# A change to a kernel

A Trainium2 kernel in Tile for eight cores. Each change is traced through the code before it is run; then its result is given, and at the end why.

## The inputs

From the reference program:

~~~python
D_MODEL = 1024
BATCH = 1
SEQ = 1024
DEPTH = 1
CHUNK = 64
CONV_WIDTH = 512
CONV_GROUPS = 8
CONV_TAPS = 3
N_HEADS = 8
HEAD_DIM = 64
ATTN_WIDTH = N_HEADS * HEAD_DIM
D_FF = 4 * D_MODEL
Q_BLOCK = 128
N_MOD = 6
EPS = 1e-6
IN_COLS = 3 * CONV_WIDTH + 3 * ATTN_WIDTH + 2 * D_MODEL
kernel_name = "hybrid_shortconv_stickbreaking_block"
_drawn_inputs = setup_float32
def setup_float32(seed: int = 0) -> dict:
    key = jax.random.key(0)
    ks = jax.random.split(key, 16)
    f32 = jnp.float32
    L, D = DEPTH, D_MODEL
    def nrm(k, shape, fan_in):
        return jax.random.normal(k, shape, f32) * (fan_in ** -0.5)
    def gain(k):
        return 1.0 + 0.05 * jax.random.normal(k, (L, D), f32)
    return {
        "x": jax.random.normal(ks[0], (BATCH, SEQ, D), f32),
        "c": jax.random.normal(ks[1], (BATCH, D), f32),
        "w_ada": nrm(ks[2], (L, D, N_MOD * D), D) * 0.5,
        "b_ada": 0.01 * jax.random.normal(ks[3], (L, N_MOD * D), f32),
        "g_pre_mix": gain(ks[4]),
        "g_post_mix": gain(ks[5]),
        "g_pre_mlp": gain(ks[6]),
        "g_post_mlp": gain(ks[7]),
        "w_in": nrm(ks[8], (L, D, IN_COLS), D),
        "conv_w": nrm(ks[9], (L, CONV_TAPS, CONV_WIDTH), CONV_TAPS),
        "w_proj_conv": nrm(ks[10], (L, CONV_WIDTH, D), CONV_WIDTH),
        "w_proj_attn": nrm(ks[11], (L, ATTN_WIDTH, D), ATTN_WIDTH),
        "w_out": nrm(ks[12], (L, D, D), D),
        "w_mlp_in": nrm(ks[13], (L, D, D_FF), D),
        "w_mlp_out": nrm(ks[14], (L, D_FF, D), D_FF),
    }
def setup_float32(seed=0):
    import zlib
    import numpy as np
    out = dict(_drawn_inputs(seed))
    spreads = {}
    factors = {'b_ada': 3.55, 'g_post_mlp': 2.777}
    for name, (base, spread) in spreads.items():
        noise = np.random.default_rng([zlib.crc32(name.encode()), seed]).standard_normal(out[name].shape)
        drawn = base * np.exp(spread * noise) if base else spread * noise
        out[name] = __import__('jax').numpy.asarray(drawn.astype(out[name].dtype))
    for name, factor in factors.items():
        out[name] = (out[name] * factor).astype(out[name].dtype)
    return out
def setup_inputs():
    return {k: jnp.asarray(v).astype(jnp.bfloat16) for k, v in setup_float32(0).items()}
~~~

## The kernel

This version passes the check below. Lines that stand in the diff are not repeated here, as marked.

~~~python
from contextlib import ExitStack
import numpy as np
from concourse import mybir, bass
import concourse.tile as tile
from concourse.libnrt import PhysicalAddress, get_dma_mask_from_physical, logical_to_physical_core_id
ACT = mybir.ActivationFunctionType
ALU = mybir.AluOpType
AX = mybir.AxisListType
BF = mybir.dt.bfloat16
F32 = mybir.dt.float32
ET = mybir.EngineType
G8 = [list(range(8))]
SH = ("core_a", "core_b", "hbm")
EPS = 1e-6
NEG = 30000.0
def input_shard_spec():
    return {
        "x": (None, SH, None),
        "w_ada": (None, SH, None),
        "c": (None, SH),
        "conv_w": (None, None, SH),
    }
def _consts():
    j = np.arange(128)[:, None]
    m = np.arange(128)[None, :]
    ident = (j == m).astype(np.float32)
    ntri = -(j >= m).astype(np.float32)
    nones = -np.ones((128, 128), np.float32)
    mask = np.where(j >= m, -NEG, 0.0).astype(np.float32)
    return np.concatenate([ident, ntri, nones, mask], axis=1).astype(mybir.dt.np(BF))
def _parity():
    r = np.arange(8)[:, None] % 2
    return np.repeat(r, 128, axis=1).astype(np.float32).astype(mybir.dt.np(BF))
def kernel(tc, ins, outs):
    nc = tc.nc
    x_in = ins["x"][0]
    out = outs[0][0]
    pid = nc.partition_id()
    es = ExitStack()
    with es:
        sb = es.enter_context(tc.sbuf_pool(name="sb", bufs=1))
        ps = es.enter_context(tc.psum_pool(name="ps", bufs=1))
        es1 = ExitStack()
# ... lines 44 to 54 stand in the diff
        nc.sync.dma_start(out=xr[:], in_=x_in)
        cT = small("cT", 1, BF)
        nc.scalar.dma_start(out=cT[:], in_=ins["c"][:, :].rearrange("b p -> p b"))
        wada = s1.tile([128, 6144], BF, name="wada")
        wa_in = ins["w_ada"][0]
        nc.scalar.dma_start(out=wada[:, 0:2048], in_=wa_in[:, 0:2048])
        cst = sb.tile([128, 512], BF, name="cst")
        ctab = nc.inline_tensor(_consts(), name="consts_tab")
        ptab = nc.inline_tensor(_parity(), name="parity_tab")
        nc.sync.dma_start(out=cst[:], in_=ctab[:])
        ident = cst[:, 0:128]
        ntri = cst[:, 128:256]
        nones = cst[:, 256:384]
        maskb = cst[:, 384:512]
        prm = s1.tile([128, 128], BF, name="prm")
        nc.vector.memset(prm[:], 0.0)
        prm2 = s1.tile([128, 128], BF, name="prm2")
# ... lines 72 to 79 stand in the diff
        wcol(4)
# ... lines 81 to 87 stand in the diff
            tc.add_manual_dep(d.ins, inst.ins.name, mybir.DependencyInfo(mybir.DependencyClass.Sync, mybir.DependencyReason.DATA), reason=why)
        def bulk(dst, src):
            d = nc.sync.dma_start(out=dst, in_=src)
            while gates:
                after(d, gates.pop(), "gate")
            if len(chain) >= 2:
                after(d, chain[-2], "throttle")
            chain.append(d)
        mhalf = small("mhalf")
        nc.gpsimd.memset(mhalf[:], -0.5)
        def rsqrt(r, m):
            e = sb.tile([128, 1], F32, name="rse", tag="rse", bufs=4)
            nc.gpsimd.tensor_scalar(e[:], m[:], EPS, None, ALU.add)
            nc.gpsimd.tensor_tensor(r[:], e[:], mhalf[:], ALU.pow)
        mgA = sb.tile([128, 8, 16], F32, name="mgA")
        mgB = sb.tile([128, 8, 32], F32, name="mgB")
        hTa = s1.tile([128, 8, 4, 128], BF, name="hTa")
        hTb = s1.tile([128, 8, 4, 128], BF, name="hTb")
        tG = sb.tile([128, 8, 2, 128], BF, name="tG")
        Ec = sb.tile([128, 8, 128], BF, name="Ec")
        Ea = sb.tile([128, 8, 128], BF, name="Ea")
        junk = s1.tile([128, 1024], BF, name="junk")
        ssx = small("ssx")
        nc.scalar.activation(junk[:], xr[:], ACT.Square, scale=1.0 / 32.0, accum_out=ssx[:])
        rsx = small("rsx")
        rsqrt(rsx, ssx)
# ... lines 114 to 120 stand in the diff
        for j in range(16):
            nc.tensor.matmul(mpA[:, j:j + 1], lhsT=wada[:, j * 128:(j + 1) * 128], rhs=cT[:], start=True, stop=True)
        xp = tp_tile("xp")
        xT = s1.tile([128, 8, 128], BF, name="xT")
        for k in range(8):
            nc.tensor.transpose(xp[:, k, :], xh[:, k * 128:(k + 1) * 128], ident)
        nc.vector.tensor_copy(xT[:, 0:4, :], xp[:, 0:4, :])
        nc.scalar.copy(xT[:, 4:8, :], xp[:, 4:8, :])
        msA = small("msA", 16)
        nc.vector.tensor_copy(msA[:], mpA[:, 0:16])
        prmT_ps = mm_tile("prmT_ps")
        nc.tensor.matmul(prmT_ps[:, 0:128], lhsT=prm[:], rhs=ident, start=True, stop=True)
        prmT = small("prmT", 128)
        nc.vector.tensor_copy(prmT[:], prmT_ps[:, 0:128])
        cs = ExitStack()
        cc = cs.enter_context(tc.collective(replica_groups=G8, shared_outs=[mgA[:], hTa[:], hTb[:], mgB[:], tG[:], Ec[:], Ea[:]], sems=7))
        sA, sXa, sXb, sB, sC, sAt, sG = cc.sems
        iA = cc.remote_dma_broadcast_einops(mgA[:], msA[:], remote_sem=sA, repeat="R p f -> S p R f")
        iXa = cc.remote_dma_broadcast_einops(hTa[:].rearrange("p r k t -> p r (k t)"), xT[:, 0:4, :].rearrange("p k t -> p (k t)"), remote_sem=sXa, repeat="R p f -> S p R f")
        iXb = cc.remote_dma_broadcast_einops(hTb[:].rearrange("p r k t -> p r (k t)"), xT[:, 4:8, :].rearrange("p k t -> p (k t)"), remote_sem=sXb, repeat="R p f -> S p R f")
        hold()
        cc.wait_inc(sA, iA, acquire=[mgA[:]])
        keep_warm(12)
        def mod_sum(mg, lo, n, nm):
            md = small("md" + nm, n)
            nc.vector.tensor_reduce(md[:], mg[:].rearrange("p r j -> p j r"), axis=AX.X, op=ALU.add)
            nc.vector.tensor_tensor(md[:], md[:], prmT[:, lo:lo + n], ALU.add)
            return md
        md1 = mod_sum(mgA, 0, 16, "a")
        gs1 = small("gs1", 8)
        nc.vector.scalar_tensor_tensor(gs1[:], md1[:, 8:16], 1.0, prmT[:, 48:56], ALU.add, ALU.mult)
        sh1 = small("sh1", 8, BF)
        nc.vector.tensor_copy(sh1[:], md1[:, 0:8])
        cc.wait_inc(sXa, iXa, acquire=[hTa[:]])
        cc.wait_inc(sXb, iXb, acquire=[hTb[:]])
        wt = s1.tile([128, 8, 640], BF, name="wt")
        def wscale(k, lo, hi, act=False):
            if act:
                nc.scalar.activation(wt[:, k, lo:hi], wraw[:, k, lo:hi], ACT.Copy, scale=gs1[:, k:k + 1])
            else:
# ... lines 161 to 166 stand in the diff
        nc.sync.dma_start(out=prm2[0:8, :], in_=ins["g_pre_mlp"][0].rearrange("(j p) -> j p", p=128))
        nc.sync.dma_start(out=prm2[8:16, :], in_=ins["g_post_mix"][0].rearrange("(j p) -> j p", p=128))
        nc.sync.dma_start(out=prm2[16:24, :], in_=ins["g_post_mlp"][0].rearrange("(j p) -> j p", p=128))
        for i in range(2):
            nc.sync.dma_start(out=prm2[32:35, 64 * i:64 * i + 64], in_=ins["conv_w"][0])
        nc.sync.dma_start(out=prm2[36:37, :], in_=ptab[bass.ds(pid, 1), :])
        bulk(wada[:, 2048:4096], wa_in[:, 2048:4096])
        bulk(wada[:, 4096:6144], wa_in[:, 4096:6144])
        wpc = sb.tile([128, 4, 1024], BF, name="wpc")
        wpa = sb.tile([128, 4, 1024], BF, name="wpa")
        wo = sb.tile([128, 8, 1024], BF, name="wo")
        for dst, nm in ((wpc, "w_proj_conv"), (wpa, "w_proj_attn")):
            for h in range(2):
                bulk(dst[:, 2 * h:2 * h + 2, :], ins[nm][0][256 * h:256 * (h + 1), :].rearrange("(s p) n -> p s n", p=128))
        for h in range(4):
            bulk(wo[:, 2 * h:2 * h + 2, :], ins["w_out"][0][256 * h:256 * (h + 1), :].rearrange("(k p) n -> p k n", p=128))
        w1 = ins["w_mlp_in"][0]
        w2 = ins["w_mlp_out"][0]
        NG = 8
        wis, wos = [], []
        def load_group(g, pool, bufs):
            a = pool.tile([128, 8, 512], BF, name="wi", tag="w8", bufs=bufs)
            b = pool.tile([128, 4, 1024], BF, name="wmo", tag="w8", bufs=bufs)
            for h in range(2):
                bulk(a[:, 4 * h:4 * h + 4, :], w1[512 * h:512 * (h + 1), g * 512:(g + 1) * 512].rearrange("(k p) n -> p k n", p=128))
            for h in range(2):
                bulk(b[:, 2 * h:2 * h + 2, :], w2[g * 512 + 256 * h:g * 512 + 256 * (h + 1), :].rearrange("(k p) n -> p k n", p=128))
            wis.append(a)
            wos.append(b)
        load_group(0, sb, 4)
        load_group(1, sb, 4)
        pb = mm_tile("pb")
        bias = small("bias", 5)
        bq = small("bq")
        bg = small("bg", 2)
        def biasmm(gs):
            for g in gs:
                for k in range(8):
                    nc.tensor.matmul(pb[:, g:g + 1], lhsT=wraw[:, k, g * 128:(g + 1) * 128], rhs=sh1[:, k:k + 1], start=(k == 0), stop=(k == 7))
            nc.vector.tensor_copy(bias[:, gs[0]:gs[-1] + 1], pb[:, gs[0]:gs[-1] + 1])
        def hx(k, c):
            t = hTa if k < 4 else hTb
            return t[:, 4 * c:4 * c + 4, k % 4, :]
        def proj(p, g, c, ks):
            for k in ks:
                nc.tensor.matmul(p[:], lhsT=wt[:, k, g * 128:(g + 1) * 128], rhs=hx(k, c), start=(k == 0), stop=(k == 7))
        qT = s1.tile([64, 1024], BF, name="qT")
        kT = s1.tile([64, 1024], BF, name="kT")
        vT = s1.tile([128, 1024], BF, name="vT")
        vN = s1.tile([128, 8, 128], BF, name="vN")
        bS = s1.tile([128, 512], BF, name="bS")
        uS = s1.tile([128, 1024], BF, name="uS")
# ... lines 219 to 243 stand in the diff
        m_even = small("m_even")
# ... lines 245 to 321 stand in the diff
            for lo, gcol, sc in ((0, 8, 0.5), (24, 16, 1.0)):
                v = small("v%d" % gcol, 8)
                nc.vector.scalar_tensor_tensor(v[:], md2[:, lo:lo + 8], sc, prmT2[:, gcol:gcol + 8], ALU.mult, ALU.mult)
                D = s1.tile([128, 8, 128], BF, name="D", tag="D", bufs=2)
                for j in range(8):
# ... lines 327 to 333 stand in the diff
                p = mm_tile("pv")
# ... lines 335 to 386 stand in the diff
        Ea2 = sb.tile([128, 4, 128], BF, name="Ea2")
        for e2, e in ((Ec2, Ec), (Ea2, Ea)):
            ev = e[:].rearrange("p (s two) f -> p s two f", two=2)
            nc.vector.tensor_tensor(e2[:], ev[:, :, 0, :], ev[:, :, 1, :], ALU.add)
        r1 = bvec(Ds[0], "1")
        r2 = bvec(Ds[1], "2")
        sh2 = mods[0][:, 8:16]
        es1.close()
        s2 = es.enter_context(tc.sbuf_pool(name="s2", bufs=1, reuse_waits="tile"))
# ... lines 396 to 402 stand in the diff
            return p
        m1 = s2.tile([128, 2, 512], BF, name="m1")
        m2 = s2.tile([128, 2, 512], BF, name="m2")
        mT = s2.tile([128, 8, 128], BF, name="mT")
        pyc = [ymm(Ec2, wpc, h) for h in range(2)]
        pya = [ymm(Ea2, wpa, h) for h in range(2)]
        def r3(ap):
            return ap.rearrange("p (k t) -> p k t", k=4)
        def gate(h, i):
            return tG[:, 4 * i + 2 * h:4 * i + 2 * h + 2, :, :].rearrange("p r j t -> p (r j) t")
        for h in range(2):
            nc.vector.scalar_tensor_tensor(r3(m1[:, h, :]), gate(h, 0), 1.0, r3(pyc[h][:]), ALU.add, ALU.mult)
        for h in range(2):
# ... lines 416 to 422 stand in the diff
                    nc.tensor.matmul(pm[h][:], lhsT=mT[:, k, :], rhs=wo[:, k, H[h]], start=(k == 0), stop=(k == 7))
        um = s2.tile([128, 1024], F32, name="um", tag="um")
        x1 = s2.tile([128, 1024], F32, name="x1")
        jk2 = s2.tile([128, 512], BF, name="jk2")
# ... lines 427 to 470 stand in the diff
            rl = s2.tile([128, 512], BF, name="rl", tag="rl", bufs=2)
            nc.scalar.activation(rl[:], p[:], ACT.Relu)
            f = s2.tile([128, 512], BF, name="ff", tag="ff", bufs=2)
            nc.vector.tensor_tensor(f[:], rl[:], rl[:], ALU.mult)
            ffs.append(f)
        def mlp_out(g):
            for j in range(4):
                for h in range(2):
                    nc.tensor.matmul(pf[h][:], lhsT=ffs[g][:, j * 128:(j + 1) * 128], rhs=wos[g][:, j, H[h]], start=(g == 0 and j == 0), stop=(g == NG - 1 and j == 3))
        mlp_in(0)
        for g in range(1, NG):
            if g == 2:
                load_group(7, sb, 4)
            mlp_in(g)
            mlp_out(g - 1)
        mlp_out(NG - 1)
        uf = s2.tile([128, 1024], F32, name="uf", tag="um")
        res = s2.tile([128, 1024], BF, name="res")
        for h in range(2):
            nc.vector.tensor_tensor(uf[:, H[h]], pf[h][:], r2[:, H[h]], ALU.mult)
        sqf = small("sqf", 2)
        for h in range(2):
            nc.scalar.activation(jk[:], pf[h][:], ACT.Square, scale=1.0 / 32.0, accum_out=sqf[:, h:h + 1])
        fin = [sb.tile([128, 8, 512], BF, name="fin", tag="w8", bufs=4) for _ in range(2)]
        cf = es.enter_context(tc.collective(replica_groups=G8, shared_outs=[fin[0][:], fin[1][:]], sems=2))
        rf = small("rf")
        sf = small("sf")
        nc.gpsimd.tensor_scalar(sf[:], sqf[:, 0:1], sqf[:, 1:2], EPS, ALU.add, ALU.add)
        nc.gpsimd.tensor_tensor(rf[:], sf[:], mhalf[:], ALU.pow)
        outr = out.rearrange("(r p) f -> p r f", p=128)
        for h in range(2):
            nc.vector.scalar_tensor_tensor(res[:, H[h]], uf[:, H[h]], rf[:], x1[:, H[h]], ALU.mult, ALU.add)
            nc.sync.dma_start(out=outr[:, 0, H[h]], in_=res[:, H[h]])
        for arm in tc.SwitchCoreId([ET.Pool, ET.SP], n=256):
            me = arm.logical % 8
            base = arm.logical - me
            root = logical_to_physical_core_id(base, arm.pa.node_id, trn_type="TRN2")
            tgt = PhysicalAddress.from_phys(root)
            mask = get_dma_mask_from_physical(arm.pa.phys, tgt.phys)
            if me == 0:
                cf.wait_entry_barrier(synchronizes=[fin[0][:], fin[1][:]])
                inc = sum(bin(get_dma_mask_from_physical(logical_to_physical_core_id(base + r, arm.pa.node_id, trn_type="TRN2"), tgt.phys)).count("1") for r in range(1, 8))
                for h in range(2):
                    cf.wait_inc(cf.sems[h], inc, acquire=[fin[h][:]])
                    nc.sync.dma_start(out=outr[:, 1:8, H[h]], in_=fin[h][:, 1:8, :])
            else:
                for h in range(2):
                    cf.remote_dma(fin[h][:, me, :], res[:, H[h]], remote_sem=cf.sems[h], pid=tgt.pnc, routing_id=tgt.rid, dma_engine_mask=mask)
~~~

## The check

Each version is built for the chip and then run in the instruction-level simulator with its race detector on. The run must end, and the outputs must be finite and agree with the reference within bounds. A version can fail by a data race, a semaphore race, a deadlock, NaN or inf, wrong values, a read of memory that it has not written, or a refusal by the build. The simulator fills memory that was never written with NaN and refuses most reads of bytes that still belong to an earlier tile. Tile gives a tile its slot at its first write; tiles of one tag take their slots in the order in which the code first writes them, while other ready work may be reordered; a deadlock over slots is found when the kernel is built.

## Change 1, to the kernel above

~~~diff
--- before.py
+++ after.py
@@ -44,11 +44,13 @@
         s1 = es1.enter_context(tc.sbuf_pool(name="s1", bufs=1))
         es.enter_context(tc.manual_schedule(engines={ET.PE, ET.Activation, ET.DVE, ET.Pool, ET.SP}))
         def mm_tile(name):
-            return ps.tile([128, 512], F32, name=name, tag="mm", bufs=5)
+            return ps.tile([128, 512], F32, name=name, tag="mm", bufs=2)
+        def zz_tile(name):
+            return ps.tile([128, 512], F32, name=name, tag="zz", bufs=4)
         def tp_tile(name):
             return ps.tile([128, 8, 128], BF, name=name, tag="tp", bufs=1)
         def acc_tile(name):
-            return ps.tile([128, 512], F32, name=name, tag="acc", bufs=2)
+            return ps.tile([128, 512], F32, name=name, tag="acc", bufs=1)
         def small(name, n=1, dt=F32):
             return sb.tile([128, n], dt, name=name)
         xr = sb.tile([128, 1024], BF, name="xr")
@@ -72,8 +74,11 @@
         nc.vector.memset(prm2[:], 0.0)
         w_in = ins["w_in"][0]
         wraw = s1.tile([128, 8, 640], BF, name="wraw")
+        gates = []
         def wcol(s):
-            nc.sync.dma_start(out=wraw[:, :, 64 * s:64 * s + 64], in_=w_in[:, bass.ds(pid * 64 + 512 * s, 64)].rearrange("(k p) n -> p k n", p=128))
+            d = nc.sync.dma_start(out=wraw[:, :, 64 * s:64 * s + 64], in_=w_in[:, bass.ds(pid * 64 + 512 * s, 64)].rearrange("(k p) n -> p k n", p=128))
+            while gates:
+                after(d, gates.pop(), "gate")
         wcol(3)
         nc.sync.dma_start(out=prm[0:48, :], in_=ins["b_ada"][0].rearrange("(j p) -> j p", p=128))
         nc.sync.dma_start(out=prm[48:56, :], in_=ins["g_pre_mix"][0].rearrange("(j p) -> j p", p=128))
@@ -81,7 +86,6 @@
         wcol(2)
         wcol(5)
         chain = []
-        gates = []
         def hold():
             gates.append(nc.gpsimd.nop())
         def after(d, inst, why):
@@ -114,7 +118,7 @@
         xh = s1.tile([128, 1024], BF, name="xh")
         nc.vector.tensor_scalar(xh[:], xr[:], rsx[:], None, ALU.mult)
         def keep_warm(n, w=512):
-            warm = mm_tile("warm")
+            warm = acc_tile("warm")
             for _ in range(n):
                 nc.tensor.matmul(warm[:, 0:w], lhsT=ident, rhs=cst[:, 0:w], start=True, stop=True)
         mpA = mm_tile("mpA")
@@ -161,6 +165,8 @@
                 nc.vector.tensor_scalar(wt[:, k, lo:hi], wraw[:, k, lo:hi], gs1[:, k:k + 1], None, ALU.mult)
         for k in range(8):
             wscale(k, 128, 384, act=(k % 4 == 2))
+        dsp = small("dsp")
+        nc.scalar.activation(dsp[:], mhalf[:], ACT.Softplus)
         wcol(0)
         wcol(1)
         nc.sync.dma_start(out=wraw[:, :, 384:640], in_=w_in[:, bass.ds(pid * 256 + 3072, 256)].rearrange("(k p) n -> p k n", p=128))
@@ -219,25 +225,30 @@
         vc = s1.tile([128, 514], BF, name="vc")
         nc.vector.memset(vc[0:64, 0:2], 0.0)
         H = [slice(0, 512), slice(512, 1024)]
-        p1 = [mm_tile("p1"), None]
-        p2 = [mm_tile("p2"), None]
+        p1 = [None, None]
+        p2 = [None, None]
         for c in range(2):
-            if c:
-                p1[1], p2[1] = acc_tile("p1"), acc_tile("p2")
+            p1[c], p2[c] = zz_tile("p1"), zz_tile("p2")
             proj(p1[c], 1, c, range(0, 4))
             proj(p2[c], 2, c, range(0, 4))
         biasmm([1, 2])
         nc.vector.tensor_scalar(bq[:], bias[:, 1:2], 0.125, None, ALU.mult)
+        def u_evac(c):
+            nc.vector.tensor_scalar(uS[64:128, H[c]], p1[c][0:64, :], bias[0:64, 1:2], None, ALU.add)
+        def v_evac(c):
+            nc.vector.tensor_scalar(vT[64:128, H[c]], p2[c][64:128, :], bias[64:128, 2:3], None, ALU.add)
         for c in range(2):
             proj(p1[c], 1, c, range(4, 8))
             nc.scalar.activation(qT[:, H[c]], p1[c][64:128, :], ACT.Identity, bias=bq[64:128, :], scale=0.125)
             proj(p2[c], 2, c, range(4, 8))
             nc.vector.tensor_scalar(kT[:, H[c]], p2[c][0:64, :], bias[0:64, 2:3], None, ALU.add)
+            if c == 0:
+                u_evac(0)
+                v_evac(0)
+        u_evac(1)
+        v_evac(1)
         prmT2_ps = tp_tile("prmT2_ps")
         nc.tensor.transpose(prmT2_ps[:, 0, :], prm2[:], ident)
-        for c in range(2):
-            nc.vector.tensor_scalar(vT[64:128, H[c]], p2[c][64:128, :], bias[64:128, 2:3], None, ALU.add)
-            nc.vector.tensor_scalar(uS[64:128, H[c]], p1[c][0:64, :], bias[0:64, 1:2], None, ALU.add)
         prmT2 = small("prmT2", 128)
         nc.vector.tensor_copy(prmT2[:], prmT2_ps[:, 0, :])
         m_odd = prmT2[:, 36:37]
@@ -245,77 +256,77 @@
         nc.vector.tensor_scalar(m_even[:], m_odd, -1.0, 1.0, ALU.mult, ALU.add)
         for k in range(8):
             wscale(k, 0, 128)
-        biasmm([0])
-        sp = {}
-        def qlo(i, c):
-            return max(0, 128 * (i - 4 * c))
-        def zmm(p, i, c, first_only):
-            lo = qlo(i, c)
-            diag = i >= 4 * c
-            nc.tensor.matmul(p[:, lo:512], lhsT=kT[:, i * 128:(i + 1) * 128], rhs=qT[:, c * 512 + lo:(c + 1) * 512], start=True, stop=first_only and not diag)
-            if diag:
-                nc.tensor.matmul(p[:, lo:lo + 128], lhsT=ident, rhs=maskb, start=False, stop=first_only)
-        Ss = {}
-        def softplus(i, c):
-            p = mm_tile("pz")
-            zmm(p, i, c, True)
-            lo = qlo(i, c)
-            s = s1.tile([128, 512], BF, name="sp", tag="sp", bufs=12)
-            nc.scalar.activation(s[:, lo:512], p[:, lo:512], ACT.Softplus)
-            sp[i, c] = s
-        def running(i, c):
-            last = 4 * c + 3
-            if i == last - 1:
-                Ss[i, c] = sp[last, c]
-            elif i < last - 1:
-                S = s1.tile([128, 512], BF, name="S", tag="S", bufs=10)
-                lo, lo2 = qlo(i + 1, c), qlo(i + 2, c)
-                if lo2 > lo:
-                    nc.vector.tensor_copy(S[:, lo:lo2], sp[i + 1, c][:, lo:lo2])
-                nc.vector.tensor_tensor(S[:, lo2:512], Ss[i + 1, c][:, lo2:512], sp[i + 1, c][:, lo2:512], ALU.add)
-                Ss[i, c] = S
-        for i in (3, 2, 1, 0):
-            softplus(i, 0)
-            running(i, 0)
-        vp = tp_tile("vp")
-        for t in range(8):
-            nc.tensor.transpose(vp[:, t, 0:64], vT[64:128, t * 128:(t + 1) * 128], ident[64:128, 64:128])
-        nc.vector.tensor_scalar(vN[:, :, 0:64], vp[:, :, 0:64], m_even[:], None, ALU.mult)
-        nc.vector.tensor_scalar(vN[:, :, 64:128], vp[:, :, 0:64], m_odd, None, ALU.mult)
-        p0 = [None, None]
-        for c in range(2):
-            p0[c] = acc_tile("p0")
-            for n, i in enumerate((7, 6, 5, 4) if c == 0 else (3, 2, 1, 0)):
-                softplus(i, 1)
-                proj(p0[c], 0, c, range(2 * n, 2 * n + 2))
-                running(i, 1)
-            P = slice(64 * c, 64 * c + 64)
-            nc.vector.scalar_tensor_tensor(vc[P, 2:514], p0[c][64:128, :], bias[64:128, 0:1], uS[64:128, H[c]], ALU.add, ALU.mult)
-            nc.vector.tensor_scalar(bS[P, :], p0[c][0:64, :], bias[0:64, 0:1], None, ALU.add)
-        mpB = mm_tile("mpB")
-        for j in range(32):
-            nc.tensor.matmul(mpB[:, j:j + 1], lhsT=wada[:, (16 + j) * 128:(17 + j) * 128], rhs=cT[:], start=True, stop=True)
-        msB = small("msB", 32)
-        nc.vector.tensor_copy(msB[:], mpB[:, 0:32])
-        iB = cc.remote_dma_broadcast_einops(mgB[:], msB[:], remote_sem=sB, repeat="R p f -> S p R f")
-        nc.vector.tensor_copy(vc[64:128, 0:2], vc[0:64, 512:514])
-        ya = s1.tile([128, 512], BF, name="ya")
-        yb = s1.tile([128, 512], BF, name="yb")
-        nc.vector.tensor_scalar(ya[:], vc[:, 2:514], prmT2[:, 34:35], None, ALU.mult)
-        nc.vector.scalar_tensor_tensor(yb[:], vc[:, 1:513], prmT2[:, 33:34], ya[:], ALU.mult, ALU.add)
-        nc.vector.scalar_tensor_tensor(ya[:], vc[:, 0:512], prmT2[:, 32:33], yb[:], ALU.mult, ALU.add)
-        nc.vector.tensor_tensor(yb[:], ya[:], bS[:], ALU.mult)
-        oC = s1.tile([128, 1024], BF, name="oC")
-        for c in range(2):
-            P = slice(64 * c, 64 * c + 64)
-            nc.vector.tensor_scalar(oC[0:64, H[c]], yb[P, :], m_even[P, :], None, ALU.mult)
-            nc.vector.tensor_scalar(oC[64:128, H[c]], yb[P, :], m_odd[P, :], None, ALU.mult)
-        iC = cc.remote_dma_broadcast_einops(Ec[:], oC[:].rearrange("p (s f) -> p s f", s=8), remote_sem=sC, rearrange="R p S f -> S p R f")
-        cc.wait_inc(sB, iB, acquire=[mgB[:]])
         ones = small("ones", 128, BF)
         nc.vector.memset(ones[:], 1.0)
+        oC = s1.tile([128, 1024], BF, name="oC")
+        tg = s1.tile([128, 8, 2, 128], BF, name="tg")
+        msB = small("msB", 32)
+        incs = {}
+        tanhs = []
+        phase = {"exp": False}
+        def f_vp():
+            vp = tp_tile("vp")
+            for t in range(8):
+                nc.tensor.transpose(vp[:, t, 0:64], vT[64:128, t * 128:(t + 1) * 128], ident[64:128, 64:128])
+            nc.vector.tensor_scalar(vN[:, :, 0:64], vp[:, :, 0:64], m_even[:], None, ALU.mult)
+            nc.vector.tensor_scalar(vN[:, :, 64:128], vp[:, :, 0:64], m_odd, None, ALU.mult)
+        def f_modb():
+            mpB = mm_tile("mpB")
+            for j in range(32):
+                nc.tensor.matmul(mpB[:, j:j + 1], lhsT=wada[:, (16 + j) * 128:(17 + j) * 128], rhs=cT[:], start=True, stop=True)
+            nc.vector.tensor_copy(msB[:], mpB[:, 0:32])
+            incs["B"] = cc.remote_dma_broadcast_einops(mgB[:], msB[:], remote_sem=sB, repeat="R p f -> S p R f")
+            cc.wait_inc(sB, incs["B"], acquire=[mgB[:]])
+        p0 = [None, None]
+        def f_p0(c, n):
+            def run():
+                if n == 0:
+                    p0[c] = mm_tile("p0")
+                proj(p0[c], 0, c, range(2 * n, 2 * n + 2))
+                if n == 3:
+                    P = slice(64 * c, 64 * c + 64)
+                    nc.vector.scalar_tensor_tensor(vc[P, 2:514], p0[c][64:128, :], bias[64:128, 0:1], uS[64:128, H[c]], ALU.add, ALU.mult)
+                    nc.vector.tensor_scalar(bS[P, :], p0[c][0:64, :], bias[0:64, 0:1], None, ALU.add)
+                    if c == 1:
+                        conv_taps()
+            return run
+        def conv_taps():
+            nc.vector.tensor_copy(vc[64:128, 0:2], vc[0:64, 512:514])
+            ya = s1.tile([128, 512], BF, name="ya")
+            yb = s1.tile([128, 512], BF, name="yb")
+            nc.vector.tensor_scalar(ya[:], vc[:, 2:514], prmT2[:, 34:35], None, ALU.mult)
+            nc.vector.scalar_tensor_tensor(yb[:], vc[:, 1:513], prmT2[:, 33:34], ya[:], ALU.mult, ALU.add)
+            nc.vector.scalar_tensor_tensor(ya[:], vc[:, 0:512], prmT2[:, 32:33], yb[:], ALU.mult, ALU.add)
+            nc.vector.tensor_tensor(yb[:], ya[:], bS[:], ALU.mult)
+            for c in range(2):
+                P = slice(64 * c, 64 * c + 64)
+                nc.vector.tensor_scalar(oC[0:64, H[c]], yb[P, :], m_even[P, :], None, ALU.mult)
+                nc.vector.tensor_scalar(oC[64:128, H[c]], yb[P, :], m_odd[P, :], None, ALU.mult)
+            incs["C"] = cc.remote_dma_broadcast_einops(Ec[:], oC[:].rearrange("p (s f) -> p s f", s=8), remote_sem=sC, rearrange="R p S f -> S p R f")
+        def f_wg():
+            biasmm([3, 4])
+            nc.vector.tensor_scalar(bg[:], bias[:, 3:5], 0.5, None, ALU.mult)
+            for k in range(8):
+                wscale(k, 384, 640)
+        pgs = {}
+        def f_pg(c, i, n):
+            def run():
+                if n == 0:
+                    pgs[c, i] = mm_tile("pg")
+                proj(pgs[c, i], 3 + i, c, range(2 * n, 2 * n + 2))
+                if n == 3:
+                    tanhs.append((c, i))
+                    if phase["exp"]:
+                        flush_tanh()
+            return run
+        def flush_tanh():
+            while tanhs:
+                c, i = tanhs.pop(0)
+                nc.scalar.activation(tg[:, 4 * c:4 * c + 4, i, :], pgs[c, i][:].rearrange("p (s t) -> p s t", s=4), ACT.Tanh, bias=bg[:, i:i + 1], scale=0.5)
         Ds = []
+        mods = []
         gs2 = small("gs2", 8)
+        vcol2 = small("vcol2", 8)
         def modvecs():
             md2 = mod_sum(mgB, 16, 32, "b")
             nc.vector.scalar_tensor_tensor(gs2[:], md2[:, 16:24], 1.0, prmT2[:, 0:8], ALU.add, ALU.mult)
@@ -327,7 +338,6 @@
                     nc.vector.tensor_scalar(D[:, j, :], ident, v[:, j:j + 1], None, ALU.mult)
                 Ds.append(D)
             mods.append(md2)
-        mods = []
         def bvec(D, nm):
             r = sb.tile([128, 1024], F32, name="r" + nm)
             for h in range(2):
@@ -335,52 +345,99 @@
                 nc.tensor.matmul(p[:], lhsT=ones[:], rhs=D[:, 4 * h:4 * h + 4, :].rearrange("p a b -> p (a b)"), start=True, stop=True)
                 nc.vector.tensor_copy(r[:, H[h]], p[:])
             return r
-        for k in range(8):
-            wscale(k, 384, 640)
+        fillers = [f_vp, lambda: biasmm([0])] + [f_p0(c, n) for c in range(2) for n in range(4)]
+        fillers += [f_modb, f_wg]
+        fillers += [f_pg(c, i, n) for c in range(2) for i in range(2) for n in range(4)]
+        def fill(n):
+            for _ in range(n):
+                if fillers:
+                    fillers.pop(0)()
+        sp, Ss, zs, ats, po = {}, {}, {}, {}, {}
         oS = s1.tile([128, 1024], BF, name="oS")
-        po = {}
-        pend = []
-        def av(a, i, c):
+        zcol = small("zcol", 128, BF)
+        nc.vector.memset(zcol[:], 0.0)
+        def qlo(i, c):
+            return max(0, 128 * (i - 4 * c))
+        def zt(i, c):
+            p = zz_tile("pz")
             lo = qlo(i, c)
-            nc.tensor.matmul(po[c][:, lo:512], lhsT=vN[:, i, :], rhs=a[:, lo:512], start=(i == 0), stop=(i == 4 * c + 3))
-            if i == 4 * c + 3:
-                nc.vector.tensor_copy(oS[:, H[c]], po[c][:])
-        def block2(i, c):
+            diag = i >= 4 * c
+            nc.tensor.matmul(p[:, lo:512], lhsT=kT[:, i * 128:(i + 1) * 128], rhs=qT[:, c * 512 + lo:(c + 1) * 512], start=True, stop=not diag)
+            if diag:
+                nc.tensor.matmul(p[:, lo:lo + 128], lhsT=ident, rhs=maskb, start=False, stop=True)
+            s = s1.tile([128, 512], BF, name="sp", tag="sp", bufs=8)
+            nc.scalar.activation(s[:, lo:512], p[:, lo:512], ACT.Softplus)
+            zs[i, c], sp[i, c] = p, s
             last = 4 * c + 3
+            if i == last - 1:
+                Ss[i, c] = sp[last, c]
+            elif i < last - 1:
+                S = s1.tile([128, 512], BF, name="S", tag="S", bufs=6)
+                l1, l2 = qlo(i + 1, c), qlo(i + 2, c)
+                if l2 > l1:
+                    nc.vector.tensor_copy(S[:, l1:l2], sp[i + 1, c][:, l1:l2])
+                nc.vector.tensor_tensor(S[:, l2:512], Ss[i + 1, c][:, l2:512], sp[i + 1, c][:, l2:512], ALU.add)
+                Ss[i, c] = S
+        def tri(i, c):
+            p = zs[i, c]
             lo = qlo(i, c)
-            if i == 0:
-                po[c] = acc_tile("po")
-            p = mm_tile("pc")
-            zmm(p, i, c, False)
-            nc.tensor.matmul(p[:, lo:512], lhsT=ntri, rhs=sp[i, c][:, lo:512], start=False, stop=(i == last))
+            last = 4 * c + 3
+            nc.tensor.matmul(p[:, lo:512], lhsT=ntri, rhs=sp[i, c][:, lo:512], start=False, stop=(i == last), skip_group_check=True)
             if i < last:
                 l1 = qlo(i + 1, c)
-                nc.tensor.matmul(p[:, l1:512], lhsT=nones, rhs=Ss[i, c][:, l1:512], start=False, stop=True)
+                nc.tensor.matmul(p[:, l1:512], lhsT=nones, rhs=Ss[i, c][:, l1:512], start=False, stop=True, skip_group_check=True)
             a = s1.tile([128, 512], BF, name="aT", tag="aT", bufs=4)
             nc.scalar.activation(a[:, lo:512], p[:, lo:512], ACT.Exp)
-            pend.append((a, i, c))
-            if len(pend) > 2:
-                av(*pend.pop(0))
-        for c in range(2):
-            for i in range(4 * c + 4):
-                block2(i, c)
-                if c == 1 and i == 1:
-                    modvecs()
-        biasmm([3, 4])
-        nc.vector.tensor_scalar(bg[:], bias[:, 3:5], 0.5, None, ALU.mult)
-        for args in pend:
-            av(*args)
+            ats[i, c] = a
+        def av(i, c):
+            lo = qlo(i, c)
+            if i == 4 * c + 3:
+                po[c] = acc_tile("po")
+                nc.tensor.matmul(po[c][:], lhsT=zcol[:], rhs=cst[:], start=True, stop=False)
+            nc.tensor.matmul(po[c][:, lo:512], lhsT=vN[:, i, :], rhs=ats[i, c][:, lo:512], start=False, stop=(i == 0))
+            if i == 0:
+                nc.vector.tensor_copy(oS[:, H[c]], po[c][:])
+        P1 = [(i, 0) for i in (3, 2, 1, 0)]
+        P2 = [(i, 1) for i in (7, 6, 5, 4)]
+        P3 = [(i, 1) for i in (3, 2, 1, 0)]
+        for t in P1:
+            zt(*t)
+        fill(4)
+        for t in P1:
+            tri(*t)
+        phase["exp"] = True
+        fill(6)
+        phase["exp"] = False
+        for t, u in zip(P1, P2):
+            av(*t)
+            zt(*u)
+        fill(5)
+        for t in P2:
+            tri(*t)
+        phase["exp"] = True
+        flush_tanh()
+        fill(6)
+        phase["exp"] = False
+        for t, u in zip(P2, P3):
+            av(*t)
+            zt(*u)
+            fill(1)
+        modvecs()
+        fill(1)
+        for t in P3:
+            tri(*t)
+            phase["exp"] = True
+            flush_tanh()
+            fill(1)
+        for t in P3:
+            fill(1)
+            av(*t)
         iAt = cc.remote_dma_broadcast_einops(Ea[:], oS[:].rearrange("p (s f) -> p s f", s=8), remote_sem=sAt, rearrange="R p S f -> S p R f")
-        cc.wait_inc(sC, iC, acquire=[Ec[:]])
+        fill(100)
+        flush_tanh()
+        cc.wait_inc(sC, incs["C"], acquire=[Ec[:]])
         cc.wait_inc(sAt, iAt, acquire=[Ea[:]])
-        tg = s1.tile([128, 8, 2, 128], BF, name="tg")
-        for c in range(2):
-            for i in range(2):
-                p = mm_tile("pg")
-                proj(p, 3 + i, c, range(8))
-                nc.scalar.activation(tg[:, 4 * c:4 * c + 4, i, :], p[:].rearrange("p (s t) -> p s t", s=4), ACT.Tanh, bias=bg[:, i:i + 1], scale=0.5)
         iG = cc.remote_dma_broadcast_einops(tG[:].rearrange("p r i t -> p r (i t)"), tg[:].rearrange("p s i t -> p s (i t)"), remote_sem=sG, rearrange="R p S f -> S p R f")
-        hold()
         cc.wait_inc(sG, iG, acquire=[tG[:]])
         cs.close()
         Ec2 = sb.tile([128, 4, 128], BF, name="Ec2")
@@ -396,7 +453,7 @@
         for g in range(2, 7):
             load_group(g, s2, 10)
         def ymm(E, w, h):
-            p = mm_tile("py")
+            p = zz_tile("py")
             for m in range(4):
                 for s in range(4):
                     nc.tensor.matmul(p[:, m * 128:(m + 1) * 128], lhsT=w[:, s, (4 * h + m) * 128:(4 * h + m + 1) * 128], rhs=E[:, s, :], start=(s == 0), stop=(s == 3))
@@ -416,7 +473,7 @@
             nc.vector.scalar_tensor_tensor(r3(m2[:, h, :]), gate(h, 1), 1.0, r3(pya[h][:]), ALU.add, ALU.mult)
             nc.vector.tensor_tensor(mT[:, 4 * h:4 * h + 4, :], r3(m1[:, h, :]), r3(m2[:, h, :]), ALU.add)
         jk = s2.tile([128, 512], BF, name="jk")
-        pm = [acc_tile("pm") for _ in range(2)]
+        pm = [mm_tile("pm") for _ in range(2)]
         for kh in range(2):
             for h in range(2):
                 for k in range(4 * kh, 4 * kh + 4):
@@ -427,44 +484,52 @@
         sqA = small("sqA", 2)
         sqB = small("sqB", 2)
         sqC = small("sqC", 2)
-        for h in range(2):
+        ssxe = small("ssxe")
+        nc.vector.tensor_scalar(ssxe[:], ssx[:], EPS, None, ALU.add)
+        sA_, rm, rx, tC, tB = (small(n) for n in ("sA_", "rm", "rx", "tC", "tB"))
+        def sqa(h):
             nc.scalar.activation(jk[:], pm[h][:], ACT.Square, scale=0.5 / 32.0, accum_out=sqA[:, h:h + 1])
+        def sqc(h):
+            nc.scalar.activation(jk[:], um[:, H[h]], ACT.Square, scale=1.0 / 32.0, accum_out=sqC[:, h:h + 1])
+        def umf(h):
             nc.vector.tensor_tensor(um[:, H[h]], pm[h][:], r1[:, H[h]], ALU.mult)
-            nc.scalar.activation(jk[:], um[:, H[h]], ACT.Square, scale=1.0 / 32.0, accum_out=sqC[:, h:h + 1])
+        def sqb(h):
             nc.vector.scalar_tensor_tensor(jk2[:], um[:, H[h]], 2.0 / 1024.0, xr[:, H[h]], ALU.mult, ALU.mult, accum_out=sqB[:, h:h + 1])
-        rm = small("rm")
-        sA_ = small("sA_")
+        sqa(0)
+        umf(0)
+        sqb(0)
+        sqa(1)
+        umf(1)
+        sqc(0)
+        sqc(1)
+        sqb(1)
         nc.gpsimd.tensor_scalar(sA_[:], sqA[:, 0:1], sqA[:, 1:2], EPS, ALU.add, ALU.add)
         nc.gpsimd.tensor_tensor(rm[:], sA_[:], mhalf[:], ALU.pow)
-        tB = small("tB")
-        tC = small("tC")
-        nc.gpsimd.tensor_tensor(tB[:], sqB[:, 0:1], sqB[:, 1:2], ALU.add)
-        nc.gpsimd.tensor_scalar(tC[:], sqC[:, 0:1], sqC[:, 1:2], rm[:], ALU.add, ALU.mult)
-        nc.gpsimd.tensor_tensor(tC[:], tC[:], tB[:], ALU.add)
-        nc.gpsimd.tensor_scalar(tC[:], tC[:], rm[:], ssx[:], ALU.mult, ALU.add)
-        nc.gpsimd.tensor_scalar(tC[:], tC[:], 0.0, EPS, ALU.max, ALU.add)
-        rx = small("rx")
+        nc.vector.tensor_tensor(tB[:], sqB[:, 0:1], sqB[:, 1:2], ALU.add)
+        nc.vector.tensor_scalar(tC[:], sqC[:, 0:1], sqC[:, 1:2], rm[:], ALU.add, ALU.mult)
+        nc.vector.tensor_scalar(tC[:], tC[:], tB[:], rm[:], ALU.add, ALU.mult)
+        nc.vector.tensor_scalar(tC[:], tC[:], ssxe[:], EPS, ALU.add, ALU.max)
         nc.gpsimd.tensor_tensor(rx[:], tC[:], mhalf[:], ALU.pow)
-        keep_warm(26)
+        keep_warm(13)
+        xh2 = s2.tile([128, 1024], BF, name="xh2")
+        hp = [tp_tile("hp"), ps.tile([128, 8, 128], BF, name="hp2", tag="zz", bufs=4)]
+        h2T = s2.tile([128, 8, 128], BF, name="h2T")
         for h in range(2):
             nc.vector.scalar_tensor_tensor(x1[:, H[h]], um[:, H[h]], rm[:], xr[:, H[h]], ALU.mult, ALU.add)
-        xh2 = s2.tile([128, 1024], BF, name="xh2")
-        hp = [tp_tile("hp"), ps.tile([128, 8, 128], BF, name="hp2", tag="mm", bufs=5)]
-        h2T = s2.tile([128, 8, 128], BF, name="h2T")
-        for h in range(2):
-            nc.vector.tensor_scalar(xh2[:, H[h]], x1[:, H[h]], rx[:], None, ALU.mult)
+        nc.scalar.activation(xh2[:, H[0]], x1[:, H[0]], ACT.Copy, scale=rx[:])
+        nc.vector.tensor_scalar(xh2[:, H[1]], x1[:, H[1]], rx[:], None, ALU.mult)
         for h in range(2):
             for k in range(4 * h, 4 * h + 4):
                 nc.tensor.transpose(hp[h][:, k, :], xh2[:, k * 128:(k + 1) * 128], ident)
             for k in range(4 * h, 4 * h + 4):
-                if k % 2 == 0:
+                if h == 1:
                     nc.vector.tensor_scalar(h2T[:, k, :], hp[h][:, k, :], gs2[:, k:k + 1], sh2[:, k:k + 1], ALU.mult, ALU.add)
                 else:
                     nc.scalar.activation(h2T[:, k, :], hp[h][:, k, :], ACT.Identity, bias=sh2[:, k:k + 1], scale=gs2[:, k:k + 1])
-        pf = [acc_tile("pf") for _ in range(2)]
+        pf = [mm_tile("pf") for _ in range(2)]
         ffs = []
         def mlp_in(g):
-            p = mm_tile("pff")
+            p = zz_tile("pff")
             for j in range(4):
                 for k in range(8):
                     nc.tensor.matmul(p[:, j * 128:(j + 1) * 128], lhsT=wis[g][:, k, j * 128:(j + 1) * 128], rhs=h2T[:, k, :], start=(k == 0), stop=(k == 7))
~~~

### Trace

1. Hunks in order.
 - PSUM tags: mm 5→2, new zz 4, acc 2→1, tp 1.
 - `gates` moves up and `wcol` pops it.
 - `keep_warm` goes to acc.
 - New `dsp` Softplus on ACT before `wcol(0)`.
 - p1/p2 go to zz, with evacuations per chunk.
 - Attention is rebuilt: z stays in PSUM from Softplus to Exp, sp 8, S 6, aT 4, with a filler list for vp, p0, mod B, gates and tanh.
 - The second `hold()` is gone.
 - py and hp2 go to zz; pm and pf to mm.
 - The RMS chain moves partly to DVE, xh2 half to ACT, and h2T is split by half.

2. PSUM space. 2+4+1+1 = 8 tiles of 2 KiB (512 fp32, or 8×128 bf16). The Trainium skill's PSUM page gives eight banks, so the fit is exact. The hp2 tile names `tag="zz", bufs=4`, matching `zz_tile`.

3. Is `after` defined when `wcol` calls it? The calls `wcol(3)`, `wcol(4)`, `wcol(2)`, `wcol(5)` find `gates` empty. `hold()` runs after iXb; `wcol(0)` then pops its Pool nop, and `def after` has run by then. SP waits for a nop that sits before `cc.wait_inc(sA...)`. What precedes it on Pool needs wada's first 2048 columns (ACT queue), cT, xr and prm loads, all issued before `wcol(0)`. No cycle. `wscale(k, 128, 384)` uses columns from wcol 2 to 5, also earlier.

4. `dsp`: input mhalf, written by `nc.gpsimd.memset(mhalf[:], -0.5)`. The output is never read, so it is harmless. `vcol2` is never written or read; it takes no slot, since a slot comes at first write.

5. mm with two slots, by first write: mpA, prmT_ps, pb, p0[0], p0[1], mpB, pg(0,0), pg(0,1), pg(1,0), pg(1,1), pv, pm, pf. pb lives until `biasmm([3, 4])`, so p0[0], p0[1] and mpB must share one slot. Could that lock? The fills are 4: vp, bias0, p0(0,0), p0(0,1); then 6: p0(0,2), p0(0,3), p0(1,0..3). p0[0] is read by the two DVE lines at n==3 before p0[1] is written, and those need only uS and bias. p0[1] is read likewise, then mpB takes the slot and `tensor_copy(msB...)` frees it. `f_wg` then ends pb.

6. Gates. fill(5): modb, wg, pg(0,0,0..2). `flush_tanh()` finds an empty list. fill(6): pg(0,0,3) with `phase["exp"]` true emits tanh; pg(0,1,0..3) emits tanh; then pg(1,0,0), whose slot is freed by tanh(0,0), already ahead on ACT. The four fill(1) with P3: pg(1,0,1..3), whose tanh is queued, then pg(1,1,0), in the slot of pg(0,1), which was flushed. fill(1): pg(1,1,1). In the P3 tri loop the first `flush_tanh()` emits tanh(1,0); fills give pg(1,1,2) and pg(1,1,3), which flushes. All 28 fillers are consumed and all four tg blocks are written before iG. This closes without a cycle.

7. zz with four slots. p1[0], p2[0], p1[1], p2[1] fill it. P1's first z waits for qT and `u_evac(0)`; the fourth waits for `v_evac(1)`: all emitted earlier. z(7,1) comes after `tri` of all P1, so its slot is freed by Exp(3,0). z(3,1) is freed by Exp(7,1). ACT order is Softplus P1, Exp P1, Softplus P2, Exp P2, so no Exp waits on a later Softplus.

8. sp: eight slots, twelve tiles. The ninth, sp(3,1), takes a P1 tile; the last readers of those are tri P1, emitted earlier. sp(4,1) is still live when zt(3,1) forms S, and it is in the second four. S: (1,0), (0,0), (5,1), (4,1), (3,1), (2,1), (1,1), (0,1): the seventh and eighth reuse the P1 ones, whose reads are done. aT: four per phase, and `av` of P1 is emitted before tri P2. No lock.

9. Does accumulation after a Softplus read keep z? `zt` writes with start=True at lo:512, the mask adds with start=False, then `tri` adds ntri with start=False. The PSUM page says engine reads do not change the bits and first_mm clears them over the bank; one tile owns each zz bank, so no other start=True and no transpose lands between. `stop` has no effect on data. The tile's dependency orders the PE write behind the ACT read. `skip_group_check=True` is given where a stopped group reopens.

10. Ranges. For i=2, c=0: lo=256, l1=384, Ss=sp(3,0) valid from 384, read from 384. For i=1: S copied 256:384 and added 384:512, read from 256. For i=3, c=1: qlo(4,1)=0 and qlo(5,1)=128, so copy 0:128, add 128:512; read from 0. All written.

11. `av` runs descending. The opener is `lhsT=zcol, rhs=cst` over all 512 columns with start=True: zeros times finite constants (up to 30000) give 0 and set the bits. i=3 then adds only columns 384:512, i=0 all. vN is filled by f_vp in the first fill. po[1] needs the one acc slot, freed by the oS copy at av(0,0). Sum order aside, the values equal the old ones.

12. Pool order is now iC, iB, wait sB, iAt, waits sC and sAt, iG, wait sG. Each core sends iB before waiting for it, and iB depends only on wada and cT; iC on oC, from DVE work that needs no remote data from sB. Is mgB read too soon? `modvecs` follows `acquire=[mgB[:]]`. Each semaphore keeps one use.

13. The removed second `hold()` was a gate on the first bulk of load_group(2). SP now waits only for s1 tile releases (`reuse_waits="tile"`). All s1 loads precede those on SP, so nothing that releases s1 is stuck behind them.

14. Space: sp and S shrink by four 1 KiB tiles each; zcol adds 256 B and the small columns little. oC and tg only move up.

15. Tail. tC = ((ΣsqC·rm + tB)·rm + ssx + EPS) max EPS, identical to before. DVE's tensor_scalar takes two fp32 pointer scalars (rm, tB, ssxe), which share a dtype as the DVE pages require. DVE waits for Pool's rm, and rm for ACT's sqA: sqa(1) precedes sqc(0), which waits on umf(0). rx goes back to Pool after tC. No circle. pm[h] is read by ACT and DVE; same-bank accesses are serialised. xh2's first half on ACT uses a [128,1] scale, legal by the ScalarE page. hp[0] is read by ACT, hp[1] by DVE; every k of h2T is written once. pf follows umf(1) and sqa(1), which free pm.

16. p1/p2 evacuation: operands and partitions are as before, only earlier; `bias` columns 1 and 2 come from `biasmm([1, 2])` before. biasmm([0]) precedes the p0 reads of column 0, and its start clears bits in pb's bank, not data.

17. Weighing: no fault was found. The riskiest new access is the tri accumulation onto z after Softplus; it is closed by `zs[i, c], sp[i, c] = p, s` keeping the bank, with start=False throughout. A remaining doubt is the group bookkeeping, covered by `skip_group_check=True`. Forecast: the version should pass.

Verdict before the run: it passes the check (chance of passing: 85 in 100).

### Result

The version passed the check.

## Why change 1 passed

A near version deadlocked:

~~~text
concourse.bass_interp.DeadlockException: Deadlock detected!
Tile pg_580 (needed by I-581, InstMatmult from kernel.py::218) is waiting for a slot of tag 'mm' of pool 'ps' (bufs=2); all of that tag's slots are held by pg_547, pg_571.
If the tiles on a line above must be live at the same time, raise bufs= for their tag or give some of them another tag.
Core 0, ins I-582, InstMatmult from kernel.py::218 deadlocked waiting for instruction I-581, InstMatmult from kernel.py::218 to start in instruction I-582
Core 0, ins I-584, InstMatmult from kernel.py::393 deadlocked waiting for instruction I-582, InstMatmult from kernel.py::218 to start in instruction I-584
[cut]
~~~

From that version to this one:

~~~diff
--- before.py
+++ after.py
@@ -264,4 +264,5 @@
         incs = {}
         tanhs = []
+        phase = {"exp": False}
         def f_vp():
             vp = tp_tile("vp")
@@ -316,4 +317,6 @@
                 if n == 3:
                     tanhs.append((c, i))
+                    if phase["exp"]:
+                        flush_tanh()
             return run
         def flush_tanh():
@@ -403,5 +406,7 @@
         for t in P1:
             tri(*t)
+        phase["exp"] = True
         fill(6)
+        phase["exp"] = False
         for t, u in zip(P1, P2):
             av(*t)
@@ -410,6 +415,8 @@
         for t in P2:
             tri(*t)
+        phase["exp"] = True
         flush_tanh()
         fill(6)
+        phase["exp"] = False
         for t, u in zip(P2, P3):
             av(*t)
@@ -420,6 +427,7 @@
         for t in P3:
             tri(*t)
+            phase["exp"] = True
+            flush_tanh()
             fill(1)
-            flush_tanh()
         for t in P3:
             fill(1)
~~~

The place that could most easily have broken is tag 'mm', cut to `bufs=2` while four `pg` tiles are made one after another by fillers. All five engines are listed in `tc.manual_schedule`, and the message shows PE keeping the written order: I-584 waits behind I-582.

In the near version the first `flush_tanh()` call came before the second `fill(6)`, when the list was still empty. That `fill(6)` finishes pg(0,0), runs all of pg(0,1) and begins pg(1,0). No Tanh had been written for the first two. The next flush stood in the P3 loop, after `tri` and `fill(1)`, so on ACT it followed the four P3 Softplus and the first P3 Exp. That work needs P3 matmuls, which PE holds behind pg(1,0). Hence a cycle. The message fits: `pg_580` waits for a slot, held by `pg_547` and `pg_571`; these are pg(1,0), pg(0,0) and pg(0,1): no Tanh had yet freed a tile, and the eight numbers between `pg_571` and `pg_580` are the eight matmuls of pg(0,1).

The lines that keep it right are `if phase["exp"]:` with `flush_tanh()` in `f_pg`, and `phase["exp"] = True` before that `fill(6)`. The Tanh of each of the first two tiles is then written before the third tile's first matmul, behind only P2's Exp on ACT. The deciding rule, a slot freed only after the last access to its tile, here the Tanh, comes from the message and the code. Tile found the deadlock while building, so nothing would have reached a chip.

The trace in hindsight. Step 6 decided it: it ran the fills and placed tanh(0,0) ahead of pg(1,0). Its counts hold: 28 fillers, two slots.

Step 12 is false in "Pool order is now iC, iB, wait sB": `cc.wait_inc` by default executes nothing and holds no engine; this core's later reads and writes of the acquired buffers wait.

Step 13 is false in "SP now waits only for s1 tile releases": `bulk` also keeps `after(d, chain[-2], "throttle")`.

Step 3 is false in "and prm loads": the sends before the nop need wada, cT, xr and `cst` for `ident`, not prm. None changes the result.

Step 17 ranked the reopened z group as riskiest, while the near version broke at the mm slots. The pass settles the acceptance of `skip_group_check=True`.

To carry over. When a PSUM tag is cut to few slots and its tiles are filled by interleaved work under a manual schedule, list the tag's tiles in first-write order and check that each slot's last reader is written before the matmul that needs that slot, and not behind work that follows that matmul.
